# A change to a kernel

A Trainium2 kernel in raw Bass. Each change is traced through the code before it is run; then its result is given, and at the end why.

## The inputs

From the reference program:

~~~python
D_MODEL = 1024
BATCH = 1
SEQ = 512
DEPTH = 1
N_META = 16
SB_BLOCK = 128
PAD = SB_BLOCK - N_META
SB_HEADS = 8
SB_HEAD_DIM = 64
SB_WIDTH = SB_HEADS * SB_HEAD_DIM
DN_HEADS = 8
DN_HEAD_DIM = 64
DN_WIDTH = DN_HEADS * DN_HEAD_DIM
DN_CONV = 4
DN_CHUNK = 64
PEER_HEADS = 8
PEER_N_KEYS = 128
PEER_N_EXPERTS = PEER_N_KEYS * PEER_N_KEYS
PEER_QUERY_DIM = 256
PEER_HALF = PEER_QUERY_DIM // 2
PEER_TOPK = 16
PEER_TOKEN_BLOCK = 256
EPS = 1e-6
IN_SPLITS = [SB_WIDTH, SB_WIDTH, SB_WIDTH, 3 * DN_WIDTH, DN_WIDTH, DN_HEADS, DN_HEADS, D_MODEL, D_MODEL]
IN_COLS = sum(IN_SPLITS)
kernel_name = "hybrid_stickbreak_gdn_peer_block"
_drawn_inputs = setup_inputs
def setup_inputs(seed: int = 0) -> dict:
    key = jax.random.key(seed)
    ks = jax.random.split(key, 20)
    f32 = jnp.float32
    def nrm(k, shape, s):
        return jax.random.normal(k, shape, f32) * s
    dt = jnp.exp(jax.random.uniform(ks[8], (DEPTH, DN_HEADS), f32, np.log(1e-3), np.log(1e-1)))
    return {
        "x": nrm(ks[0], (BATCH, SEQ, D_MODEL), 1.0),
        "meta_tokens": nrm(ks[1], (N_META, D_MODEL), 1.0),
        "norm1_g": 1.0 + nrm(ks[2], (DEPTH, D_MODEL), 0.02),
        "w_in": nrm(ks[3], (DEPTH, D_MODEL, IN_COLS), D_MODEL ** -0.5),
        "sb_q_norm_g": 1.0 + nrm(ks[4], (DEPTH, SB_HEAD_DIM), 0.02),
        "sb_k_norm_g": 1.0 + nrm(ks[5], (DEPTH, SB_HEAD_DIM), 0.02),
        "dn_conv_w": nrm(ks[6], (DEPTH, DN_CONV, 3 * DN_WIDTH), DN_CONV ** -0.5),
        "dn_a_log": jnp.log(jax.random.uniform(ks[7], (DEPTH, DN_HEADS), f32, 1.0, 16.0)),
        "dn_dt_bias": dt + jnp.log(-jnp.expm1(-dt)),
        "dn_out_norm_g": 1.0 + nrm(ks[9], (DEPTH, DN_HEAD_DIM), 0.02),
        "w_sb_out": nrm(ks[10], (DEPTH, SB_WIDTH, D_MODEL), SB_WIDTH ** -0.5),
        "w_dn_out": nrm(ks[11], (DEPTH, DN_WIDTH, D_MODEL), DN_WIDTH ** -0.5),
        "w_o": nrm(ks[12], (DEPTH, D_MODEL, D_MODEL), D_MODEL ** -0.5),
        "norm2_g": 1.0 + nrm(ks[13], (DEPTH, D_MODEL), 0.02),
        "peer_w_q": nrm(ks[14], (DEPTH, D_MODEL, PEER_HEADS * PEER_QUERY_DIM), D_MODEL ** -0.5),
        "peer_sub_keys": nrm(ks[15], (DEPTH, 2, PEER_N_KEYS, PEER_HALF), PEER_HALF ** -0.5),
        "peer_u": nrm(ks[16], (DEPTH, PEER_N_EXPERTS, D_MODEL), D_MODEL ** -0.5),
        "peer_v": nrm(ks[17], (DEPTH, PEER_N_EXPERTS, D_MODEL), 0.5),
    }
def setup_inputs(seed=0):
    import zlib
    import numpy as np
    out = dict(_drawn_inputs(seed))
    spreads = {}
    factors = {'sb_q_norm_g': 4.344, 'sb_k_norm_g': 4.16, 'dn_out_norm_g': 2.833}
    for name, (base, spread) in spreads.items():
        noise = np.random.default_rng([zlib.crc32(name.encode()), seed]).standard_normal(out[name].shape)
        drawn = base * np.exp(spread * noise) if base else spread * noise
        out[name] = __import__('jax').numpy.asarray(drawn.astype(out[name].dtype))
    for name, factor in factors.items():
        out[name] = (out[name] * factor).astype(out[name].dtype)
    return out
~~~

## The kernel

This version passes the check below. Parts that the changes do not touch are left out, as marked.

~~~python
import itertools
import math
from contextlib import ExitStack
import concourse.bass as bass
from concourse import mybir
ALU = mybir.AluOpType
ACT = mybir.ActivationFunctionType
F32 = mybir.dt.float32
F32R = mybir.dt.float32r
F16 = mybir.dt.float16
U32 = mybir.dt.uint32
AX_X = mybir.AxisListType.X
P = 128
D = 1024
DC = D // P
META = 16
SEQ = 512
TOK = META + SEQ
NT = SEQ // P
HEADS = 8
HD = 64
# ... lines 22 to 24 left out
TOPK = 16
HK = HEADS * TOPK
LEVELS = 7
# ... lines 28 to 31 left out
def both(ap, count):
    p, w = ap.shape
    return ap.rearrange("p (a w) -> p a w", a=1).broadcast_to([p, count, w])
# ... lines 35 to 40 left out
    def wait(self):
        self.eng.wait_ge(self.sem, self.base + self.count)
# ... lines 43 to 45 left out
def products(nc, out, stationary, moving, first, last):
    (sh, sl), (mh, ml) = stationary, moving
    nc.tensor.matmul(out, sh, mh, start=first, stop=False)
    nc.tensor.matmul(out, sh, ml, start=False, stop=False)
    return nc.tensor.matmul(out, sl, mh, start=False, stop=last)
def constants(nc, ctx, c):
    sb = c["sb"]
    for name in ("ones", "negones", "ident", "tri", "neglow", "blocks", "strict"):
# ... lines 54 to 60 left out
MID = TOK // 2
# ... lines 62 to 81 left out
def last_in_banks(j):
    return max([b for b in range(j) if set(chunk_banks(b)) & set(chunk_banks(j))], default=None)
ATT = [(e, kb) for e in range(2) for kb in range(NT, -1, -1)]
# ... lines 85 to 90 stand in the diff
    UNITS += [("z", _a + 2)] if _a + 2 < len(ATT) else []
    UNITS += [("soft", _a + 1)] if _a + 1 < len(ATT) else []
UNITS += [("level", 6), ("pv", 0), ("pv", 1), ("products", 6)]
A_OFF = {4: 0, 3: 128, 2: 384, 1: 768, 0: 1280}
# ... lines 95 to 97 left out
class Plan:
    def __init__(self):
        room = [("start", 8), ("sums", 4), ("grow1", 3), ("sums2", 4), ("grow2", 3), ("grow3", 3), ("grow4", 3),
                ("turned", 6)]
        room += [(("kk", n), 2) for n in range(NT + 1)] + [("inverse0", 4)]
        for u, (unit, a) in enumerate(UNITS):
            room += [(("level", a), 2)] if unit == "level" else []
            room += [(("unit", u), 1 if unit == "cum" and UNITS[u + 1][0] == "z" else 0)]
# ... lines 106 to 111 left out
        for at, (i, name, count) in enumerate(order):
# ... lines 113 to 133 left out
def front(nc, c, ap, gates_dram, mixed_dram):
    with ExitStack() as own:
        sb = lambda name, shape, dt=F32: c["sb"](own, name, shape, dt)
        sem = lambda name: own.enter_context(nc.semaphore(name))
        def in_place(name, low_name, shape):
            with ExitStack() as raw:
                whole = c["sb"](raw, name, shape)
            return whole, sb(low_name, shape, F32R)
        c["levels"], c["iota_int"] = sb("levels", [P, LEVELS, P]), sb("iota_int", [P, P], mybir.dt.int32)
# ... lines 143 to 180 left out
        qd = sb("q_decayed", [P, NT + 1, P])
        egr = sb("exp_g_row", [P, NT + 1, P])
        kbg, ktl, vb = (sb(name, [P, NT + 1, P]) for name in ("kbg", "k_tail", "v_beta"))
# ... lines 184 to 192 stand in the diff
        vns = dead[:, 2 * SEQ:2 * SEQ + (NT + 1) * P].rearrange("p (n t) -> p n t", t=P)
        bank = own.enter_context(nc.psum_tensor("psB", [P, 8, 512], F32))
        names = """consts_ready levels_set iota_set gain_scaled x_hi x_lo squared square_used sums_ready sums_done
# ... lines 196 to 200 left out
            first_level qd_ready level_ready xt_ready x_transposed x_ready y_ready y_copied x_products x_updated wt_ready
# ... lines 202 to 204 left out
        S = {name: sem(name) for name in names}
# ... lines 206 to 214 left out
        gq, gk, gdn = small[:, 16:17], small[:, 17:18], small[:, 18:19]
        a_log, dt_bias = small[:, 0:8], small[:, 8:16]
        g, beta, G, neg_beta_exp, tail, last_g = (scalars[:, k, :, :] for k in range(6))
# ... lines 218 to 224 stand in the diff
                   z_masked=8, later_ready=8, cumulated=10, att_exp=10, att_masked=8, att_out=1, att_stored=1,
                   o_normed=1, o_final=1, state_blank=1, att_inputs=1, state_decayed=1)
        inc = lambda ins, name, by=1: ins.then_inc(S[name], by)
        def waiter(eng, i):
            def wait(name, k):
                eng.wait_ge(S[name], i * PER[name] + k)
# ... lines 231 to 235 left out
        def y_bank(t):
            return 2 if t % 2 else 4
        def v_bank(n):
            return 5 if n % 2 else 2
        def half_cols(ap, a, odd):
# ... lines 241 to 246 stand in the diff
            return scalars[0:rows, kind, n, 2 * i:2 * i + 2]
        def split_at(eng, part, i, name):
            for j in PLAN.split.get((i, name), ()):
                part(j)
# ... lines 251 to 293 left out
        def _(pool):
            turn = Turn(pool, pool_steps)
            for name, value in (("eps", EPS), ("ones", 1.0), ("negones", -1.0), ("ident", 0.0), ("tri", 1.0),
                                ("neglow", -1.0), ("blocks", 0.0), ("strict", 1.0)):
                turn(pool.memset(c[name][:, :], value))
            turn(pool.iota(c["iota_int"][:, :], [[1, P]], base=0, channel_multiplier=0))
            turn.wait()
            turn.then(pool.memset(c["blocks"][0:HD, 0:HD], 1.0))
            turn.then(pool.memset(c["blocks"][HD:P, HD:P], 1.0))
# ... lines 303 to 305 left out
            turn(select(c["ident"][:, :], ALU.not_equal, 1.0, 0, [[-1, P]], 1))
            turn(select(c["tri"][:, :], ALU.is_ge, 0.0, 0, [[1, P]], -1))
            turn(select(c["strict"][:, :], ALU.is_gt, 0.0, 0, [[1, P]], -1))
            turn(select(c["neglow"][:, :], ALU.is_ge, 0.0, 0, [[-1, P]], 1))
            turn.wait()
            inc(nc.gpsimd.nop(), "consts_ready")
# ... lines 312 to 316 left out
            turn.then(pool.memset(c["levels"][:, :, :], 0.0))
            for l in range(LEVELS):
                h = 1 << l
                nb = P // (2 * h)
# ... lines 321 to 327 stand in the diff
                        for n in range(n0, n1):
                            last = nc.gpsimd.tensor_tensor(
                                rows_in[0:rows, n, slot:slot + 2, 0:cols], both(c[mask][0:rows, 0:cols], 2),
                                pair_scalar(kind, i, rows, n).rearrange("p (e a) -> p e a", a=1).broadcast_to(
                                    [rows, 2, cols]), ALU.mult)
# ... lines 333 to 335 left out
            for i in range(PAIRS):
                wait = waiter(pool, i)
                for n in range(NT + 1):
                    r = tile_rows(n)
                    wait("decay_beta", n + 1)
                    part = decays[0:r, n, :, 1, 0:r]
                    inc(nc.gpsimd.affine_select(out=part, in_=part, compare_op=ALU.is_ge, fill=0.0, base=0,
                                                pattern=[[0, 2], [1, r]], channel_multiplier=-1), "decay_masked")
                def level(l):
                    for n in range(NT + 1):
# ... lines 346 to 359 stand in the diff
                        q0 = first_query(kb)
                        d = DIAG.index((e, kb))
                        wait("z_soft", a + 1)
# ... lines 363 to 373 left out
                    if unit == "cum":
# ... lines 375 to 378 left out
                        part = a_[:, e, A_OFF[kb]:A_OFF[kb] + P]
                        inc(nc.gpsimd.affine_select(out=part, in_=part, compare_op=ALU.is_gt, fill=0.0, base=0,
# ... lines 381 to 384 left out
        def _(act):
            turn = Turn(act, act_steps)
            def hi(j):
# ... lines 388 to 391 left out
                inc(nc.scalar.activation(ring_h[:, r, :, :], ring[:, r, :, :], ACT.Copy), "w_hi")
            nc.scalar.preload_act_table_set("natural_log_exp_and_others")
            for k in range(DC):
# ... lines 395 to 397 left out
                inc(nc.scalar.activation(xh[:, k, :], x[:, k, :], ACT.Copy, scale=c["gains"][:, k:k + 1]), "x_hi")
# ... lines 399 to 432 left out
            for i in range(PAIRS):
# ... lines 434 to 453 left out
                inc(nc.scalar.activation(sq[:, 0, META:], qz[:, 0, :], ACT.Square), "squares")
# ... lines 455 to 475 left out
                for n in range(NT + 1):
                    r = tile_rows(n)
                    wait("decay_arg", n + 1)
                    if n > 0:
                        for e in range(2):
                            h = slice(e * HD, (e + 1) * HD)
                            last = nc.scalar.activation(egr[h, n, :], bank[h, grow_bank(n), e * P:(e + 1) * P], ACT.Exp)
                        inc(last, "row_exp")
                    part = decays[0:r, n, :, 1, 0:r]
                    inc(nc.scalar.activation(part, part, ACT.Exp), "decay_exp")
                    if n >= 2:
                        split(f"grow{n}")
                split("turned")
                for n in range(NT + 1):
                    split("kk", n)
# ... lines 491 to 498 stand in the diff
                        for n in range(NT + 1):
                            if (a, n) not in STEP_TILES:
# ... lines 501 to 508 stand in the diff
                        r, q0 = tile_rows(kb), first_query(kb)
                        part = az[0:r, a % 2, q0:]
                        if a == 0:
# ... lines 512 to 515 left out
                        turn.then(nc.scalar.activation(part, bank[0:r, a % 2, q0:], ACT.Abs))
                        turn.then(nc.scalar.activation(part, part, ACT.Exp, scale=-1.0))
                        inc(nc.scalar.activation(part, part, ACT.Ln, bias=c["ones"][0:r, 0:1]), "z_ln")
                    elif unit == "cum":
# ... lines 520 to 524 left out
                    split("unit", u)
                wait("wt_ready", 1)
                inc(nc.scalar.activation(wt[:, 1:, :], bank[:, 4, :].rearrange("p (n c) -> p n c", c=P), ACT.Copy),
                    "wt_copied")
                split("wt")
                for n in range(NT + 1):
                    r = tile_rows(n)
                    wait("v_new_ready", n + 1)
                    inc(nc.scalar.activation(vns[0:r, n, :], bank[0:r, v_bank(n), 0:P], ACT.Copy), "v_new_copied")
# ... lines 534 to 538 left out
                inc(nc.scalar.activation(rt[:, 0, 0:SEQ], bank[:, 3, :], ACT.Ln, bias=c["eps"][:, :],
                                         scale=1.0 / HD), "o_log")
# ... lines 541 to 544 left out
        def _(dve):
            turn = Turn(dve, dve_steps)
# ... lines 547 to 551 left out
            def take(j):
# ... lines 553 to 555 left out
                if kind in PROJ_ROWS:
# ... lines 557 to 559 left out
                    halves = lambda row: row.rearrange("p (s t) -> p s t", s=2)
# ... lines 561 to 574 left out
            def convolve(i, ws):
                done = {}
                for j in range(3, -1, -1):
                    for w in ws:
                        raw, s = proj[:, w + 1, :], 3 - j
                        tap = c["conv_w"][:, w, i, j:j + 1]
                        if s == 0:
                            dve.wait_ge(S["w_taken"], CHUNKS.index((("dq", "dk", "dv")[w], i)) + 1)
# ... lines 583 to 650 left out
            for i in range(PAIRS):
# ... lines 652 to 691 left out
                dve.wait_ge(S["w_taken"], CHUNKS.index(("q", i)) + 1)
# ... lines 693 to 699 left out
                nc.vector.scalar_tensor_tensor(out=kq[:, 1:, 1, :], in0=tiles(act_[:, 0, META:]), scalar=HD ** -0.5,
                                               in1=tiles(rt[:, 2, META:]), op0=ALU.mult, op1=ALU.mult)
                nc.vector.tensor_tensor(kq[:, 1:, 0, :], tiles(act_[:, 1, META:]), tiles(rt[:, 3, META:]), ALU.mult)
                inc(nc.vector.tensor_tensor(kq[:, 0, 0, 0:META], act_[:, 1, 0:META], rt[:, 3, 0:META], ALU.mult),
# ... lines 704 to 714 left out
                for out, src, kind in ((kbg, 4, 3), (ktl, 4, 4), (vb, 2, 1)):
                    nc.vector.tensor_tensor(
                        out[:, 1:, :].rearrange("p n (e d) -> p n e d", e=2),
                        bank[:, src, :].rearrange("p (n e d) -> p n e d", e=2, d=HD),
                        scalars[:, kind, 1:, 2 * i:2 * i + 2].rearrange("p n (e a) -> p n e a", a=1).broadcast_to(
                            [P, NT, 2, HD]), ALU.mult)
                for out, src, kind in ((ktl, 0, 4), (vb, P, 1)):
                    last = nc.vector.tensor_tensor(
                        out[0:META, 0, :].rearrange("p (e d) -> p e d", e=2),
                        bank[0:META, 5, src:src + P].rearrange("p (e d) -> p e d", e=2),
                        pair_scalar(kind, i, META, 0).rearrange("p (e a) -> p e a", a=1).broadcast_to([META, 2, HD]),
                        ALU.mult)
                inc(last, "kv_ready")
                at("turned")
                for n in range(NT + 1):
# ... lines 730 to 732 left out
                    inc(nc.vector.tensor_tensor(
                        mtat[0:r, n, :, 0:w, 0:r],
                        bank[0:r, kk_bank(n):kk_bank(n) + 2, 0:w * r].rearrange("p e (w c) -> p e w c", w=w),
                        decays[0:r, n, :, 0:w, 0:r], ALU.mult), "kk_used")
                    at("kk", n)
# ... lines 738 to 750 stand in the diff
                        for n in range(NT + 1):
# ... lines 752 to 764 stand in the diff
                    elif unit == "soft":
                        e, kb = ATT[a]
                        r, q0 = tile_rows(kb), first_query(kb)
# ... lines 768 to 773 left out
                    elif unit == "pv" and a == 1:
# ... lines 775 to 778 left out
                    at("unit", u)
                wait("x_updated", len(STEP_TILES))
                for e in range(2):
                    last = nc.vector.memset(bank[e * HD:(e + 1) * HD, 3, (1 - e) * HD:(2 - e) * HD], 0.0)
# ... lines 783 to 810 left out
        def _(pe):
            mm = nc.tensor.matmul
# ... lines 813 to 828 left out
            def v_step(t, n, k):
                lo_col = 0 if n == 0 else tile_cols(n)[0]
                tokens = tuple(part[:, k, lo_col:lo_col + P] for part in (xh, xl))
                for s in range(2):
                    cols = slice(s * MID, (s + 1) * MID)
# ... lines 834 to 871 left out
            for i in range(PAIRS):
                wait = waiter(pe, i)
                half = lambda e: slice(e * HD, (e + 1) * HD)
# ... lines 875 to 885 left out
                def grow(n):
# ... lines 887 to 889 left out
                    inc(mm(bank[:, grow_bank(n), 0:4 * r].rearrange("p (k c) -> p k c", k=4), c["ones"][0:r, :],
# ... lines 891 to 909 left out
                for n in range(1, NT + 1):
                    lo, hi = tile_cols(n)
                    nc.tensor.transpose(bank[:, 4, (n - 1) * P:n * P], kq[:, n, 0, :], c["ident"][:, :])
                    nc.tensor.transpose(bank[:, 2, (n - 1) * P:n * P], act_[:, 2, lo:hi], c["ident"][:, :])
                nc.tensor.transpose(bank[0:META, 5, 0:P], kq[:, 0, 0, 0:META], c["ident"][:, :])
                inc(nc.tensor.transpose(bank[0:META, 5, P:2 * P], act_[:, 2, 0:META], c["ident"][:, :]), "transposed")
                fill("turned")
                wait("kv_ready", 1)
                for n in range(NT + 1):
# ... lines 919 to 921 left out
                    for e in range(2):
                        last = mm(bank[0:r, kk_bank(n) + e, 0:w * r].rearrange("p (w c) -> p w c", w=w),
                                  kq[half(e), n, 0, 0:r], kq[half(e), n, 0:w, 0:r], start=True, stop=True)
                    inc(last, "kk")
                    fill("kk", n)
                for n in range(NT + 1):
                    r = tile_rows(n)
                    if n >= 2:
# ... lines 930 to 936 stand in the diff
                for u, (unit, a) in enumerate(UNITS):
                    tiles = [n for n in range(NT + 1) if (a, n) in STEP_TILES]
# ... lines 939 to 954 stand in the diff
                    elif unit == "products":
                        for n in tiles:
                            t, r = STEP_TILES.index((a, n)), tile_rows(n)
# ... lines 958 to 972 stand in the diff
                        r, q0 = tile_rows(kb), first_query(kb)
                        lo, hi = tile_cols(kb)
                        if a == 0:
# ... lines 976 to 978 left out
                        inc(mm(bank[0:r, a % 2, q0:], kn[half(e), lo:hi], qn[half(e), q0:], start=True, stop=False,
                               skip_group_check=True), "z_scores")
                    elif unit == "cum":
                        e, kb = ATT[a]
                        r, q0 = tile_rows(kb), first_query(kb)
                        if kb:
                            wait("z_masked", DIAG.index((e, kb)) + 1)
                        else:
                            wait("z_soft", a + 1)
                        last = mm(bank[0:r, a % 2, q0:], c["neglow"][0:r, 0:r], sp_[0:r, a % 2, q0:], start=False,
                                  stop=kb == NT, skip_group_check=True)
                        if kb < NT:
                            later = q0 + P if kb else 0
                            wait("later_ready", DIAG.index(ATT[a - 1]) + 1)
                            last = mm(bank[0:r, a % 2, later:], c["negones"][:, 0:r], acc[:, (a - 1) % 2, later:],
                                      start=False, stop=True, skip_group_check=True)
                        inc(last, "cumulated")
                    elif unit == "pv":
# ... lines 997 to 999 left out
                        for kb in range(NT + 1):
                            r, q0 = tile_rows(kb), first_query(kb)
                            last = mm(bank[half(e), 0, q0:], v[0:r, kb, i * P + e * HD:i * P + (e + 1) * HD],
                                      a_[0:r, e, A_OFF[kb]:A_OFF[kb] + SEQ - q0], start=kb == 0, stop=kb == NT)
                        if e == 1:
                            inc(last, "att_out")
                    fill("unit", u)
# ... lines 1007 to 1013 stand in the diff
                def corrected_values(n):
                    r = tile_rows(n)
# ... lines 1016 to 1022 stand in the diff
                corrected_values(0)
                for n in range(NT + 1):
                    r = tile_rows(n)
                    if n:
# ... lines 1027 to 1030 left out
                        inc(mm(bank[:, v_bank(n), 0:P], wt[:, n, :], state[:, n, :], start=False, stop=True,
                               skip_group_check=True), "v_new_ready")
                        mm(bank[:, 1, (n - 1) * P:n * P], state[:, n, :], qd[:, n, :], start=True, stop=False,
# ... lines 1034 to 1038 left out
                    if n < NT:
                        if n == 0:
                            wait("state_blank", 1)
                        for e in range(2):
                            last = mm(bank[half(e), 3, half(e)], ktl[0:r, n, half(e)], vns[0:r, n, half(e)], start=True,
                                      stop=True)
                        inc(last, "state_product")
                    if n:
                        for e in range(2):
                            last = mm(bank[half(e), 1, (n - 1) * P:n * P], vns[:, n, half(e)], mtat[:, n, e, 1, :],
# ... lines 1049 to 1053 left out
                inc(mm(bank[:, 3, :], c["blocks"][:, :], sq[:, 0, 0:SEQ], start=True, stop=True), "o_sum")
# ... lines 1055 to 1059 left out
MANY = SEQ - FEW
# ... lines 1061 to 1066 left out
BLOCK = 64
# ... lines 1068 to 1070 left out
STORED = (BLOCKS - KEPT) * BLOCK
GATE_CHUNKS = 4
STORES = [len(range(b, BLOCKS - KEPT, 2)) for b in range(2)]
HALF_ROWS = KEYS * BLOCK
# ... lines 1075 to 1078 left out
def back(nc, c, ap, mix_gates, mixed, acts_dram, gates_dram, out):
    R = 4
    N = KEYS
    u_rows, v_dram = ap["peer_u_rows"], ap["peer_v"]
    with ExitStack() as own:
        sb = lambda name, shape, dt=F32: c["sb"](own, name, shape, dt)
# ... lines 1085 to 1105 left out
        mh, ml = (sb(name, [P, 2, SEQ], F32R)[:, :, 0:MANY] for name in ("w_hi", "w_lo"))
# ... lines 1107 to 1116 left out
        cols = sb("hot_cols", [P, 4, SEQ], F16)
        gates_in, few_y = sb("gates_in", [P, 2, BLOCKS - KEPT, GATE_CHUNKS, BLOCK]), sb("few_y", [P, D])[:, :]
        scores = shared[:, HALF_ROWS:].rearrange("p (n s k) -> p n s k", n=NT, k=KEYS)
        at = 0
# ... lines 1121 to 1137 left out
        whole = shared[:, at:at + P]
        rows = [shared[:, b * HALF_ROWS:(b + 1) * HALF_ROWS].rearrange("p (j t) -> p j t", t=BLOCK) for b in range(2)]
# ... lines 1140 to 1166 left out
        S = {n: sem("e_" + n) for n in names}
        block = own.enter_context(nc.Block())
        @block.sync
        def _(sp):
# ... lines 1171 to 1188 left out
            def store_rows(b):
                sp.wait_ge(S["gates_moved"], 2 * PER_BLOCK * (b + 1))
                sp.dma_start(gates_dram[:, b, :, :], rows[b % 2]).then_inc(rows_stored[b % 2], 16)
            def load_gates(p):
                j, slot = chunk_at(p), p // GATE_CHUNKS % 2
                sp.dma_start(gates_in[:, slot, :, :, :], gates_dram[:, :, j:j + GATE_CHUNKS, :]).then_inc(
# ... lines 1195 to 1231 left out
        def _(act):
            def hi(s):
# ... lines 1234 to 1236 left out
                nc.scalar.activation(wh[:, s % R, :], raw[:, s % R, :], ACT.Copy).then_inc(S["hi_done"], 1)
            def mixed_row(k):
                act.wait_ge(mixed_loaded[k], 16)
                nc.scalar.activation(oh[:, k, :], mixer_out[:, k, :], ACT.Copy).then_inc(S["mixed_hi"], 1)
            def mix_row(m):
                act.wait_ge(S["mix_ready"], m + 1)
                nc.scalar.activation(mh_[:, m, :], parts[:, m % 2, 0, :], ACT.Copy).then_inc(S["mix_hi"], 1)
            def square(m):
# ... lines 1245 to 1249 left out
                nc.scalar.activation(oh[:, m, :], h[:, m, :], ACT.Copy, scale=gain2(m)).then_inc(S["hg_hi"], 1)
            def normed_row(k):
                act.wait_ge(S["x_normed"], k + 1)
                nc.scalar.activation(xh[:, k, :], normed[:, k % 2, FEW:], ACT.Copy).then_inc(S["x_hi"], 1)
            def store_scores(q):
                act.wait_ge(S["scored"], q + 1)
                nc.scalar.activation(scores[:, :, q, :], ps[:, 4 + q % 2, :].rearrange("p (t k) -> p t k", k=KEYS),
                                     ACT.Copy).then_inc(S["score_stored"], 1)
# ... lines 1258 to 1275 left out
            def split_w(j):
# ... lines 1277 to 1281 left out
                nc.scalar.activation(mh[:, j % 2, :], acts[:, j % R, :], ACT.Copy).then_inc(S["w_hi_done"], 1)
# ... lines 1283 to 1332 left out
        def _(pool):
# ... lines 1334 to 1340 left out
            def low(s):
                pool.wait_ge(S["lo_done"], s)
                pool.wait_ge(S["hi_done"], s + 1)
                nc.gpsimd.tensor_tensor(wl[:, s % R, :], raw[:, s % R, :], wh[:, s % R, :].bitcast(F32),
                                        ALU.subtract).then_inc(S["lo_done"], 1)
# ... lines 1346 to 1351 left out
            for m in range(DC):
                if m >= 2:
                    pool.wait_ge(S["h_ready"], m - 1)
                pool.dma_start(x[:, m % 2, :], ap["xT"][m][:, META:]).then_inc(x_loaded[m % 2], 16)
# ... lines 1356 to 1372 left out
        def _(dve):
            v = nc.vector
            def low(s):
                dve.wait_ge(S["hi_done"], s + 1)
                v.tensor_tensor(wl[:, s % R, :], raw[:, s % R, :], wh[:, s % R, :].bitcast(F32),
                                ALU.subtract).then_inc(S["lo_done"], 1)
            def mixed_row(k):
                dve.wait_ge(S["mixed_hi"], k + 1)
                v.tensor_tensor(ol[:, k, :], mixer_out[:, k, :], oh[:, k, :].bitcast(F32),
                                ALU.subtract).then_inc(S["mixed_lo"], 1)
            def mix_row(m):
                dve.wait_ge(S["mix_hi"], m + 1)
                v.tensor_tensor(ml_[:, m, :], parts[:, m % 2, 0, :], mh_[:, m, :].bitcast(F32),
                                ALU.subtract).then_inc(S["mix_lo"], 1)
# ... lines 1387 to 1395 left out
            def residual(m):
# ... lines 1397 to 1403 left out
                v.scalar_tensor_tensor(out=ol[:, m, :], in0=h[:, m, :], scalar=gain2(m), in1=oh[:, m, :].bitcast(F32),
                                       op0=ALU.mult, op1=ALU.subtract).then_inc(S["hg_lo"], 1)
# ... lines 1406 to 1416 left out
            def norm_low(k):
                dve.wait_ge(S["x_hi"], k + 1)
                v.tensor_tensor(xl[:, k, :], normed[:, k % 2, FEW:], xh[:, k, :].bitcast(F32),
                                ALU.subtract).then_inc(S["x_lo"], 1)
# ... lines 1421 to 1451 left out
            def take(i):
                dve.wait_ge(S["turned"], i)
# ... lines 1454 to 1457 left out
                v.tensor_tensor(cols[:, 3, tokens], whole, cols[:, 2, tokens], ALU.subtract).then_inc(S["taken"], 1)
                dve.wait_ge(S["taken"], i)
            def route(i):
# ... lines 1461 to 1463 left out
                halves = [(hh, k) for hh in range(HEADS) for k in range(2)]
# ... lines 1465 to 1478 left out
                for a, rows_, cols_ in CORNERS:
                    part = [P, HEADS, rows_, cols_]
# ... lines 1481 to 1492 left out
                v.tensor_tensor(gate, top, top[:, :, 0:1].broadcast_to([P, HEADS, TOPK]),
                                ALU.subtract).then_inc(S["shifted"], 1)
# ... lines 1495 to 1501 left out
                flat = lambda ap: ap.rearrange("p (h k) -> p h k", k=TOPK)
# ... lines 1503 to 1529 left out
            def few_next():
                n = next(few)
                r, turn, _ = seats[n]
# ... lines 1533 to 1535 left out
                dve.wait_ge(gathered[r], 16 * turn)
# ... lines 1537 to 1563 left out
            def weigh(p):
# ... lines 1565 to 1572 left out
                part = acts[:, p % R, 0:STORED].rearrange("p (b t) -> p b t", t=BLOCK)
                v.tensor_tensor(part, part, gates_in[:, p // GATE_CHUNKS % 2, :, j % GATE_CHUNKS, :], ALU.mult)
                part = acts[:, p % R, STORED:].rearrange("p (b t) -> p b t", t=BLOCK)
                v.tensor_tensor(part, part, kept[:, :, j, :], ALU.mult).then_inc(S["weighted"], 1)
            def low_w(j):
                dve.wait_ge(S["w_hi_done"], j + 1)
                v.tensor_tensor(ml[:, j % 2, :], acts[:, j % R, :], mh[:, j % 2, :].bitcast(F32),
                                ALU.subtract).then_inc(S["w_lo_done"], 1)
# ... lines 1581 to 1643 left out
        def _(pe):
# ... lines 1645 to 1692 left out
            def turn_rows(k):
                pe.wait_ge(S["x_normed"], k + 1)
                nc.tensor.matmul(ps[:, ROW_BANK + k // 4, (k % 4) * P:(k % 4 + 1) * P], normed[:, k % 2, 0:FEW],
                                 c["ident"][:, :], start=True, stop=True).then_inc(S["rows_turned"], 1)
            def activations(j):
# ... lines 1698 to 1702 left out
                for k in range(DC):
                    cols = slice(k * P, (k + 1) * P)
# ... lines 1705 to 1707 left out
            def turn(i):
                pe.wait_ge(S["picked_ready"], i + 1)
                if i >= 2:
                    pe.wait_ge(S["taken"], i - 1)
                for k in range(3):
                    last = nc.tensor.transpose(ps[:, TURN_BANK, k * P:(k + 1) * P], picked[:, k, :], c["ident"][:, :])
                last.then_inc(S["turned"], 1)
# ... lines 1715 to 1727 left out
            def outputs(j):
                pe.wait_ge(S["lo_done"], V + j + 1)
                pe.wait_ge(S["w_lo_done"], j + 1)
                for m in range(DC):
# ... lines 1732 to 1737 left out
                    cols = slice(m * P, (m + 1) * P)
# ... lines 1739 to 1743 left out
                        nc.tensor.matmul(ps[:, m, 0:FEW], few_y[:, m * P:(m + 1) * P], c["ident"][:, :], start=False,
                                         stop=True, skip_group_check=True).then_inc(S["y_done"], 1)
# ... lines 1746 to 1767 left out
def build(nc, ap, out):
# ... lines 1769 to 1771 left out
    acts = nc.dram_tensor("expert_acts", (KEYS, KEYS, MANY), F32).ap()
    with ExitStack() as ctx:
        c = {"sb": lambda own, name, shape, dt=F32: own.enter_context(nc.sbuf_tensor(name, shape, dt))}
# ... lines 1775 to 1789 left out
def layouts(inputs):
# ... lines 1791 to 1793 left out
    def chunks(m):
        rows, cols = m.shape
# ... lines 1796 to 1801 left out
    row = lambda g: np.broadcast_to(g.reshape(1, -1), (P, g.size))
# ... lines 1803 to 1830 left out
~~~

## The check

Each version is built for the chip and then run in the instruction-level simulator with its race detector on. The run must end, and the outputs must be finite and agree with the reference within bounds. A version can fail by a data race, a semaphore race, a deadlock, NaN or inf, wrong values, a read of memory that it has not written, or a refusal by the build. The simulator fills memory that was never written with NaN and refuses most reads of bytes that still belong to an earlier tile.

## Change 1, to the kernel above

~~~diff
--- before.py
+++ after.py
@@ -85,6 +85,7 @@
 DIAG = [x for x in ATT if x[1] > 0]
 LEVEL_TILES = [(l, n) for l in range(LEVELS) for n in range(NT + 1) if n > 0 or l < 4]
 STEP_TILES = [x for x in LEVEL_TILES if x[0] > 0]
+MASKED_TILES = [x for x in STEP_TILES if x[0] < LEVELS - 1]
 UNITS = [("z", 0), ("z", 1), ("soft", 0)]
 for _a in range(len(ATT)):
     UNITS += [("products" if _a % 2 else "level", _a // 2 + 1), ("cum", _a)]
@@ -184,9 +185,12 @@
         rows_in = sb("rows_in", [P, NT + 1, 4, P])
         decays = sb("decays", [P, NT + 1, 2, 2, P])
         mtat = sb("mtat", [P, NT + 1, 2, 2, P])
-        ml = sb("level_mt", [P, 2, NT + 1, 2, P])
-        xx = sb("inverse", [P, NT + 1, 2, 2, P])
-        ys = sb("y", [P, NT + 1, 2, P])
+        mtc, levels_c = sb("mt_blocks", [P, NT + 1, 2, HD]), sb("level_blocks", [P, LEVELS, HD])
+        ml = sb("level_mt", [P, 2, NT + 1, 2, HD])
+        x0 = sb("inverse", [P, NT + 1, 2, 2, HD])
+        xt = sb("inverse_t", [P, NT + 1, 2, P])
+        pt = sb("packed_t", [P, NT + 1, 2 * HD])
+        yp, ys0 = sb("y", [P, NT + 1, 2, 2, HD // 2]), sb("y_meta", [P, 2, META])
         wt = egr
         dead = decays[:, :, :, :, :].rearrange("p n e w t -> p (n e w t)")
         az = dead[:, 0:2 * SEQ].rearrange("p (s t) -> p s t", t=SEQ)
@@ -218,7 +222,7 @@
         PER = dict(convolved=3, silued=3, squares=4, norm_sums=4, logs=4, roots=4,
                    qk_ready=1, transposed=1, kv_ready=1, rows_ready=1, grown=5, decay_arg=5, decay_beta=5,
                    row_exp=4, decay_exp=5, decay_masked=5, kk=5, kk_used=5, first_level=5, qd_ready=1,
-                   level_ready=len(STEP_TILES), xt_ready=5, x_transposed=5, x_ready=5, y_ready=len(STEP_TILES),
+                   level_ready=len(MASKED_TILES), xt_ready=5, x_transposed=5, x_ready=5, y_ready=len(STEP_TILES),
                    y_copied=len(STEP_TILES), x_products=len(STEP_TILES), x_updated=len(STEP_TILES), wt_ready=1,
                    wt_copied=1, v_new_ready=5, v_new_copied=5, o_ready=1, state_product=4, state_ready=4, o_copied=1,
                    o_squared=1, o_sum=1, o_log=1, o_root=1, z_ready=1, z_scores=10, z_ln=10, z_soft=10,
@@ -241,6 +245,10 @@
             lead = " ".join("pqr"[:len(ap.shape) - 1])
             ap = ap.rearrange(f"{lead} (k two b) -> {lead} k two b", two=2, b=1 << a)
             return ap[:, :, odd, :] if len(lead) == 1 else ap[:, :, :, odd, :]
+        halves = [slice(0, HD), slice(HD, P)]
+        flat = lambda ap: ap.rearrange("p a b -> p (a b)")
+        def slot(n, w, r):
+            return x0[0:r, n, 0, :, 0:r] if w == 0 else xt[0:r, n, :, 0:r]
         def last_level(l, n):
             return l == LEVELS - 1 or (n == 0 and l == 3)
         def pair_scalar(kind, i, rows, n):
@@ -321,7 +329,12 @@
                 part = c["levels"][:, l, :].rearrange("p (b t w) -> p b t w", t=2, w=h)[:, :, 1, :]
                 turn.then(select(part, ALU.is_gt, 1.0, 0, [[2 * h, nb], [0, h]], -1))
                 turn(select(part, ALU.is_gt, 0.0, h, [[2 * h, nb], [0, h]], -1))
+            turn(pool.memset(yp[:, :, :, :, :], 0.0))
             turn.wait()
+            for rows in halves:
+                turn(pool.tensor_copy(levels_c[rows, :, :], c["levels"][rows, :, rows]))
+            turn.wait()
+            inc(nc.gpsimd.nop(), "levels_set")
             def grow_operands(i):
                 for slot, mask, kind in ((0, "tri", 0), (2, "ident", 1)):
                     for rows, cols, n0, n1 in ((P, P, 1, NT + 1), (META, META, 0, 1)):
@@ -346,14 +359,15 @@
                         if (l, n) not in LEVEL_TILES:
                             continue
                         r = tile_rows(n)
+                        cols = min(r, HD)
                         wait("xt_ready", n + 1)
                         if l >= 3:
                             wait("y_ready", STEP_TILES.index((l - 2, n)) + 1)
-                        inc(nc.gpsimd.tensor_tensor(ml[0:r, l % 2, n, :, 0:r], mtat[0:r, n, :, 0, 0:r],
-                                                    both(c["levels"][0:r, l, 0:r], 2), ALU.mult), "level_ready")
+                        inc(nc.gpsimd.tensor_tensor(ml[0:r, l % 2, n, :, 0:cols], mtc[0:r, n, :, 0:cols],
+                                                    both(levels_c[0:r, l, 0:cols], 2), ALU.mult), "level_ready")
                 level(1)
                 for unit, a in UNITS:
-                    if unit == "level" and a + 1 < LEVELS:
+                    if unit == "level" and a + 1 < LEVELS - 1:
                         level(a + 1)
                     if unit == "soft" and ATT[a][1] > 0:
                         e, kb = ATT[a]
@@ -491,8 +505,12 @@
                 for n in range(NT + 1):
                     r = tile_rows(n)
                     wait("x_transposed", n + 1)
-                    inc(nc.scalar.activation(xx[0:r, n, :, 0, 0:r], bank[0:r, y_bank(n), 0:2 * r].rearrange(
-                        "p (e c) -> p e c", e=2), ACT.Copy), "x_ready")
+                    if n == 0:
+                        into, turned = slot(0, 0, META), bank[0:r, y_bank(n), 0:2 * r].rearrange("p (e c) -> p e c", e=2)
+                    else:
+                        into = x0[:, n, :, :, :].rearrange("p b e c -> p e b c")
+                        turned = bank[:, y_bank(n), 0:2 * P].rearrange("p (e b c) -> p e b c", e=2, b=2)
+                    inc(nc.scalar.activation(into, turned, ACT.Copy), "x_ready")
                 split("inverse0")
                 for u, (unit, a) in enumerate(UNITS):
                     if unit == "level":
@@ -501,8 +519,22 @@
                                 continue
                             t, r = STEP_TILES.index((a, n)), tile_rows(n)
                             wait("y_ready", t + 1)
-                            inc(nc.scalar.activation(ys[0:r, n, :, 0:r], bank[0:r, y_bank(t), 0:2 * r].rearrange(
-                                "p (e c) -> p e c", e=2), ACT.Copy), "y_copied")
+                            y = bank[:, y_bank(t), 0:P]
+                            turned = bank[:, y_bank(t), P:2 * P]
+                            if n == 0:
+                                last = nc.scalar.activation(ys0[0:r, :, :], y[0:r, 0:2 * r].rearrange(
+                                    "p (e c) -> p e c", e=2), ACT.Copy)
+                            elif a < LEVELS - 1:
+                                nc.scalar.activation(pt[:, n, :], turned, ACT.Copy)
+                                for e, rows in enumerate(halves):
+                                    last = nc.scalar.activation(yp[rows, n, e, :, :], y.rearrange(
+                                        "p (b e q) -> p b e q", b=2, e=2)[rows, :, e, :], ACT.Copy)
+                            else:
+                                for rows in halves:
+                                    nc.scalar.activation(xt[rows, n, :, rows], turned[rows, :].rearrange(
+                                        "p (e c) -> p e c", e=2), ACT.Copy)
+                                last = nc.scalar.activation(pt[halves[1], n, :], y[halves[1], :], ACT.Copy)
+                            inc(last, "y_copied")
                         split("level", a)
                     elif unit == "z":
                         e, kb = ATT[a]
@@ -738,13 +770,17 @@
                 for n in range(NT + 1):
                     r = tile_rows(n)
                     wait("kk_used", n + 1)
-                    inc(nc.vector.tensor_tensor(ml[0:r, 0, n, :, 0:r], mtat[0:r, n, :, 0, 0:r],
+                    for rows in halves if n else [slice(0, META)]:
+                        nc.vector.tensor_copy(mtc[rows, n, :, 0:rows.stop - rows.start], mtat[rows, n, :, 0, rows])
+                    if n == 0 and i == 0:
+                        dve.wait_ge(S["levels_set"], 1)
+                    inc(nc.vector.tensor_tensor(xt[0:r, n, :, 0:r], mtat[0:r, n, :, 0, 0:r],
                                                 both(c["levels"][0:r, 0, 0:r], 2), ALU.mult), "first_level")
                 for n in range(NT + 1):
                     r = tile_rows(n)
                     wait("first_level", n + 1)
-                    inc(nc.vector.tensor_tensor(xx[0:r, n, :, 1, 0:r], both(c["ident"][0:r, 0:r], 2),
-                                                ml[0:r, 0, n, :, 0:r], ALU.subtract), "xt_ready")
+                    inc(nc.vector.tensor_tensor(xt[0:r, n, :, 0:r], both(c["ident"][0:r, 0:r], 2),
+                                                xt[0:r, n, :, 0:r], ALU.subtract), "xt_ready")
                 at("inverse0")
                 for u, (unit, a) in enumerate(UNITS):
                     if unit == "products":
@@ -752,13 +788,21 @@
                             if (a, n) not in STEP_TILES:
                                 continue
                             t, r = STEP_TILES.index((a, n)), tile_rows(n)
-                            w0 = 1 if last_level(a, n) else 0
+                            made = bank[:, 3 if t % 2 else 5, 0:P]
                             wait("x_products", t + 1)
-                            for w in range(w0, 2):
-                                part = half_cols(xx[0:r, n, :, w, 0:r], a, w)
-                                last = nc.vector.tensor_tensor(part, part, bank[
-                                    0:r, 3 if t % 2 else 5, w * r:(w + 1) * r].rearrange(
+                            if n == 0:
+                                for w in range(1 if last_level(a, n) else 0, 2):
+                                    part = half_cols(slot(0, w, r), a, w)
+                                    last = nc.vector.tensor_tensor(part, part, made[0:r, w * r:(w + 1) * r].rearrange(
                                         "p (e k b) -> p e k b", e=2, b=1 << a), ALU.subtract)
+                            elif a < LEVELS - 1:
+                                for b, rows in enumerate(halves):
+                                    part = half_cols(x0[rows, n, b, :, :], a, 0)
+                                    last = nc.vector.tensor_tensor(part, part, made.rearrange(
+                                        "p (e b k h) -> p e b k h", e=2, b=2, h=1 << a)[rows, :, b, :, :], ALU.subtract)
+                            else:
+                                last = nc.vector.tensor_scalar(xt[halves[0], n, :, halves[1]], made[halves[0], :].rearrange(
+                                    "p (e c) -> p e c", e=2), -1.0, None, ALU.mult)
                             inc(last, "x_updated")
                     elif unit == "level":
                         at("level", a)
@@ -930,7 +974,7 @@
                         wait("x_ready", n - 1)
                     wait("xt_ready", n + 1)
                     for e in range(2):
-                        last = nc.tensor.transpose(bank[0:r, y_bank(n), e * r:(e + 1) * r], xx[0:r, n, e, 1, 0:r],
+                        last = nc.tensor.transpose(bank[0:r, y_bank(n), e * r:(e + 1) * r], xt[0:r, n, e, 0:r],
                                                    c["ident"][0:r, 0:r])
                     inc(last, "x_transposed")
                 fill("inverse0")
@@ -939,16 +983,33 @@
                     if unit == "level":
                         for n in tiles:
                             t, r = STEP_TILES.index((a, n)), tile_rows(n)
-                            wait("level_ready", STEP_TILES.index((a, n)) + 1)
+                            if a < LEVELS - 1:
+                                wait("level_ready", MASKED_TILES.index((a, n)) + 1)
                             if a == 1:
                                 wait("x_ready", NT + 1)
                             else:
                                 wait("x_updated", STEP_TILES.index((a - 1, n)) + 1)
                             if t >= 2:
                                 wait("y_copied", t - 1)
-                            for e in range(2):
-                                last = mm(bank[0:r, y_bank(t), e * r:(e + 1) * r], ml[0:r, a % 2, n, e, 0:r],
-                                          xx[0:r, n, e, 0, 0:r], start=True, stop=True)
+                            y, turned = bank[:, y_bank(t), 0:P], bank[:, y_bank(t), P:2 * P]
+                            if n == 0:
+                                for e in range(2):
+                                    last = mm(y[0:r, e * r:(e + 1) * r], ml[0:r, a % 2, n, e, 0:r], x0[0:r, n, 0, e, 0:r],
+                                              start=True, stop=True)
+                            elif a < LEVELS - 1:
+                                for b, rows in enumerate(halves):
+                                    nc.tensor.transpose(turned[:, rows], flat(x0[rows, n, b, :, :]), c["ident"][rows, rows])
+                                last = mm(y.rearrange("p (k h) -> p k h", h=1 << a), flat(ml[:, a % 2, n, :, :]),
+                                          half_cols(x0[:, n, :, :, :].rearrange("p b e c -> p (b e c)"), a, 0),
+                                          start=True, stop=True)
+                            else:
+                                for e in range(2):
+                                    for b, rows in enumerate(halves):
+                                        mm(turned[rows, halves[e]], x0[rows, n, b, e, :], c["ident"][rows, rows],
+                                           start=True, stop=True)
+                                for e in range(2):
+                                    last = mm(y[halves[1], halves[e]], mtat[halves[0], n, e, 0, halves[1]],
+                                              x0[halves[0], n, 0, e, :], start=True, stop=True)
                             inc(last, "y_ready")
                             if n == tiles[1]:
                                 fill("level", a)
@@ -958,15 +1019,21 @@
                             wait("y_copied", t + 1)
                             if t >= 2:
                                 wait("x_updated", t - 1)
-                            for e in range(2):
-                                b = 3 if t % 2 else 5
-                                blocks = lambda w: bank[0:r, b, (2 * w + e) * r // 2:(2 * w + e + 1) * r // 2].rearrange(
+                            made = bank[:, 3 if t % 2 else 5, 0:P]
+                            for e in range(2 if n == 0 else 0):
+                                blocks = lambda w: made[0:r, (2 * w + e) * r // 2:(2 * w + e + 1) * r // 2].rearrange(
                                     "p (k b) -> p k b", b=1 << a)
                                 if not last_level(a, n):
-                                    mm(blocks(0), xx[0:r, n, e, 1, 0:r], half_cols(ys[0:r, n, e, 0:r], a, 0), start=True,
-                                       stop=True)
-                                last = mm(blocks(1), ys[0:r, n, e, 0:r], half_cols(xx[0:r, n, e, 1, 0:r], a, 1), start=True,
+                                    mm(blocks(0), xt[0:r, n, e, 0:r], half_cols(ys0[0:r, e, :], a, 0), start=True, stop=True)
+                                last = mm(blocks(1), ys0[0:r, e, :], half_cols(xt[0:r, n, e, 0:r], a, 1), start=True,
                                           stop=True)
+                            if n and a < LEVELS - 1:
+                                last = mm(made, pt[:, n, :], yp[:, n, :, :, :].rearrange("p e b q -> p (e b q)"),
+                                          start=True, stop=True)
+                            elif n:
+                                for e in range(2):
+                                    last = mm(made[halves[0], halves[e]], pt[halves[1], n, halves[e]],
+                                              xt[halves[1], n, e, halves[1]], start=True, stop=True)
                             inc(last, "x_products")
                     elif unit == "z":
                         e, kb = ATT[a]
@@ -1007,7 +1074,7 @@
                 wait("x_updated", len(STEP_TILES))
                 for n in range(1, NT + 1):
                     for e in range(2):
-                        last = mm(bank[half(e), 4, (n - 1) * P:n * P], kbg[:, n, half(e)], xx[:, n, e, 1, :], start=True,
+                        last = mm(bank[half(e), 4, (n - 1) * P:n * P], kbg[:, n, half(e)], xt[:, n, e, :], start=True,
                                   stop=True)
                 inc(last, "wt_ready")
                 fill("wt")
@@ -1016,7 +1083,7 @@
                     if n >= 2:
                         wait("v_new_copied", n - 1)
                     for e in range(2):
-                        last = mm(bank[0:r, v_bank(n), half(e)], xx[0:r, n, e, 1, 0:r], vb[0:r, n, half(e)], start=e == 0,
+                        last = mm(bank[0:r, v_bank(n), half(e)], xt[0:r, n, e, 0:r], vb[0:r, n, half(e)], start=e == 0,
                                   stop=n == 0, skip_group_check=True)
                     if n == 0:
                         inc(last, "v_new_ready")
~~~

### Trace

1. The hunks, in order.
 - `MASKED_TILES` is added: steps below level 6.
 - `ml`, `xx` and `ys` give way to `mtc`, `levels_c`, a narrower `ml`, `x0`, `xt`, `pt`, `yp` and `ys0`.
 - `PER["level_ready"]` takes the new length. `halves`, `flat` and `slot` are added.
 - Pool clears `yp`, fills `levels_c` and increments `levels_set`. It masks `mtc` by `levels_c`, for levels 1 to 5.
 - ACT copies the first inverse into `x0`. It copies `y` and `turned` into `yp`, `pt`, `ys0` or `xt`.
 - DVE packs `mtc`, builds `xt` in place, and updates `x0` or the corner of `xt`.
 - PE transposes from `xt` and does packed level and product matmuls in `y_bank(t)` and banks 3/5. Level 6 uses 64-row pieces. The `wt` and value matmuls read `xt`.

2. Space per partition. Old: 10240 + 10240 + 5120 = 25600 bytes. New: 2560 + 1792 + 5120 + 5120 + 5120 + 2560 + 2560 + 128 = 24960. It shrinks.

3. Counts. `STEP_TILES` has 5+5+5+4+4+4 = 27 entries and `MASKED_TILES` has 23. Pool runs `level(1)`, then `level(a + 1)` for a = 1 to 4: 5+5+5+4+4 = 23 increments in list order. PE waits `MASKED_TILES.index((a, n)) + 1` only below level 6. The first is 1, (3,0) is 11, and (5,4) is 23. The counts agree.

4. Setup data. Does anyone read `levels_c` or `yp` too early? Pool has `turn.wait()` before the copies and again before the nop that increments `levels_set`, so the nop does not stand in for unfinished work. DVE waits for 1 in the first pair. ACT reaches `yp` only through `y_ready`, which follows `level_ready` from later Pool work. `levels_set` was already in `names`; any other user of it would be in left-out lines.

5. Level 1 to 5 algebra, n = 1. `mtc[rows, n, e, :]` holds the diagonal block of M transposed, so `flat(ml)` is [128, (e c)]. `x0` flattened is (b e c), 256 columns; `half_cols(..., a, 0)` gives 128/h blocks of h, and `y` as `(k h)` has the same shape. Rows of the other half contribute nothing, since `x0` is zero off its diagonal blocks before level 6. The output is valid where the partition's e equals the column's e. ACT copies just those parts, [64, 2, 32], into `yp`; the other parts stay at the memset's zero.

6. `pt` holds [(e c), row], so `made` is [(b r), (e b q)]. DVE takes `[rows, :, b]` with k = 32/h. At a = 1 that is 16 blocks of 2; at a = 5, one block of 32. The target `half_cols(x0[rows, n, b, :, :], a, 0)` has the same [64, 2, 32/h, h]. Values are right.

7. Level 6. `turned[rows, halves[e]]` gives each diagonal block of the inverse transposed, copied to `xt[rows, n, :, rows]`. `y[halves[1], halves[e]]` is M10·X00. The product is contracted over partitions 64:128 of `pt` and `xt`, giving (X11·M10·X00) transposed. DVE writes its negation to the upper corner. The lower corner of `xt` is still zero from identity minus the level-0 mask. The unmasked M block is the full level-6 block, so omitting the mask changes nothing.

8. Meta tile. `ys0`, `slot(0, w, 16)` and `mtc[0:16, 0, :, 0:16]` use 16 columns throughout. Nothing unwritten is read; `last_level(3, 0)` still stops w = 0.

9. Reuse of buffers. `ml` slot 1 at level 3 waits for `y_ready` of level 1. `pt` at level a+1 is rewritten after `y_ready`, which PE gives only after `x_updated` of level a. In the next pair, DVE writes `xt` after `kk_used`, which follows a PE `kk` matmul issued after the old `xt` reads; the Trainium skill's tensor engine page says matmuls complete in program order. `mtc` is rewritten after Pool's reads, all covered by `level_ready` waits. No missing wait here.

10. PE writes within one tile are next. Below level 6:
 `for b, rows in enumerate(halves): nc.tensor.transpose(turned[:, rows], flat(x0[rows, n, b, :, :]), c["ident"][rows, rows])`.
 For t = 1, `y_bank(1)` = 2. The first transpose contracts partitions 0:64 and writes bank 2, partitions 0:128, columns 128:192. The second contracts 64:128 and writes bank 2, partitions 0:128, columns 192:256. Is there a wait between them? None; they are adjacent on the queue, and `y_ready` is only on the later matmul.

11. Does queue order close that? These are disjoint row tiles, (0,·) and (64,·). The Trainium skill's PSUM page says that different row tiles may not access one bank at the same time, that software must synchronise them, and that such writes of one tiling mode into one bank × quadrant raise a collision. The tensor engine page says that matmuls at distinct row groups run concurrently, starting about 4 ns apart. Disjoint columns do not help. The bytes themselves do not overlap, so only a bank rule is at stake.

12. Level 6 repeats it. For e = 0, b = 1, rows 64:128 write bank `y_bank(t)`, partitions 64:128. After e = 1, b = 1 has done the same, `mm(y[halves[1], halves[e]], mtat[halves[0], ...], ...)` contracts rows 0:64 into that bank and those partitions. Again nothing waits.

13. How does the older code place such pairs? `kk` contracts `kq[half(e), ...]` into `kk_bank(n) + e`, a separate bank per row half, although 2 × 256 columns would fit one bank. The old transposes here contracted all r rows from partition 0, and the `wt`, state and value products also use row ranges starting at 0. The `z` scores alternate `a % 2` and are separated by waits. So the printed passing lines do not rely on two disjoint row tiles sharing a bank unordered; the change introduces that.

14. Operand legality. Starts at 0 and 64 suit 64-wide tiles; identity slices share the stationary partitions. ACT and DVE write fp32 in SBUF, and Pool touches no PSUM. `tensor_scalar` reads a single PSUM input. Nothing to refuse.

15. Weighing. Algebra, counts, space and cross-engine waits close. What stays open is the pair of adjacent transposes from row halves 0:64 and 64:128 into one bank and the same quadrants, on every n > 0 at levels 1 to 5, plus the level-6 mix. It occurs on every schedule, since PE order is fixed. If the detector models row-tile concurrency, it is met at the first packed level as a PSUM bank conflict; if it treats PE as serial, values come out right. The forecast leans to the conflict.

Verdict before the run: it fails with a data race (chance of passing: 46 in 100).

### Result

The version failed with a data race.

~~~text
PsumBankConflict: PSUM bank conflict (core 0): PE WRITE(psB) and the earlier PE WRITE(psB) both use PSUM bank 2, partitions 0-31, and nothing orders them: the earlier instruction is PE instruction #704 and engine PE is only synchronized with PE instructions through #687. PSUM collision: two Tensor Engine matmuls from different row tiles (stationary operands at SBUF partitions 0 and 64, tiling mode 64x128) write the same PSUM bank quadrant (partitions 0-127 and 0-127) without ordering. The PE array runs different row tiles of one tiling mode concurrently; on trn2 this is NRT error 1004 (PSUM_COLLISION) at 4 or more fp32 columns per matmul and silently wrong sums at 1-2 columns.
Prior Instruction I-4196 :  PE Matmult wait:S[x_ready]>=5 out=[dt.float32@psB_set+1152:[[4096, 128], [1, 64]]] in=[dt.float32@ident_set:[[128, 64], [1, 64]], dt.float32@inverse_set+256:[[1280, 64], [1, 128]]] start_tensor_calc=True stop_tensor_calc=True is_transpose=True tile_size=(64, 128) tile_position=(0, 0) 
Current Instruction I-4197 :  PE Matmult out=[dt.float32@psB_set+1216:[[4096, 128], [1, 64]]] in=[dt.float32@ident_set+8256:[[128, 64], [1, 64]], dt.float32@inverse_set+82304:[[1280, 64], [1, 128]]] start_tensor_calc=True stop_tensor_calc=True is_transpose=True tile_size=(64, 128) tile_position=(64, 0) 
~~~

## Trying a fix

Step 10 found it, and step 12 its level-6 twin. Instructions I-4196 and I-4197 are the two `turned[:, rows]` transposes for t = 1, in bank 2, from row tiles 0 and 64. Contracting all 128 partitions leaves one row tile, so queue order suffices without a semaphore.

~~~diff
--- before.py
+++ after.py
@@ -999,5 +999,5 @@
                             elif a < LEVELS - 1:
                                 for b, rows in enumerate(halves):
-                                    nc.tensor.transpose(turned[:, rows], flat(x0[rows, n, b, :, :]), c["ident"][rows, rows])
+                                    mm(turned[:, rows], flat(x0[:, n, b, :, :]), c["ident"][:, rows], start=True, stop=True)
                                 last = mm(y.rearrange("p (k h) -> p k h", h=1 << a), flat(ml[:, a % 2, n, :, :]),
                                           half_cols(x0[:, n, :, :, :].rearrange("p b e c -> p (b e c)"), a, 0),
@@ -1006,9 +1006,9 @@
                                 for e in range(2):
                                     for b, rows in enumerate(halves):
-                                        mm(turned[rows, halves[e]], x0[rows, n, b, e, :], c["ident"][rows, rows],
+                                        mm(turned[rows, halves[e]], x0[:, n, b, e, :], c["ident"][:, rows],
                                            start=True, stop=True)
                                 for e in range(2):
-                                    last = mm(y[halves[1], halves[e]], mtat[halves[0], n, e, 0, halves[1]],
-                                              x0[halves[0], n, 0, e, :], start=True, stop=True)
+                                    last = mm(y[halves[1], halves[e]], mtat[:, n, e, 0, halves[1]],
+                                              x0[:, n, 0, e, :], start=True, stop=True)
                             inc(last, "y_ready")
                             if n == tiles[1]:
~~~

Every packed write into `y_bank(t)` now contracts 128 partitions. The identity columns select the wanted rows, and `x0[64:128, n, 0]` is still zero at level 6, so values stay; both operands are fully written for n > 0. The level-6 products keep one row tile, fenced by `x_updated`. No count or space changes. Remaining risks are a fault in left-out lines, or one hidden behind this stop. Chance of passing: 83 in 100.

The patched version passed the check.

The pass confirms that the accesses made by the packed levels and level 6 raise no refusal and that the values agree; the patched version was not run on a chip. The patch cures the fault and adds no wait. It gives up the 64-row pieces for the turns and for the level-6 `y` matmuls, and transpose mode for the turns below level 6. Its level-6 hunk was not tested alone, so no run shows that it is needed.

## Why change 1 failed

The Trainium skill's PSUM page gives the rule: writes from different row tiles of one tiling mode into one bank and quadrant collide, even at disjoint columns, and software must order them. Before the change, a level step had no `turned` transposes; its two matmuls into `y_bank(t)` each contracted all `r` rows from partition 0, so a tile's adjacent writes shared one row tile and queue order was enough. A chip is harmed too: the page measured error 1004 at 4 or more fp32 columns, and each piece wrote 64.

The trace in hindsight. The forecast was right, though its 46 left the outcome nearly even. Steps 10 and 11 decided it, and both hold. The counts in steps 2 and 3 hold as well: 25600 and 24960 bytes, 27 and 23 tiles. The result settles step 15's doubt: the detector does model row-tile concurrency. The failing run stopped before step 12's level-6 mix, so it neither confirms nor refutes that step; the patched version lacks the mix. The pass also bears out the value reasoning of steps 5 to 8, within the check's bounds. Step 13's remark that waits separate the `z` scores rests partly on left-out lines.

To carry over. When a matmul or transpose is cut into pieces contracting different partition ranges, check the stationary start partitions of PE writes that only queue order separates. Writes from different row tiles of one tiling mode into one PSUM bank and quadrant need an ordering beyond queue order, even at disjoint columns.
